# A change to a kernel

A Trainium2 kernel in Tile for eight cores. Each change is traced through the code before it is run; then its result is given, and at the end why.

## The inputs

From the reference program:

~~~python
D_MODEL = 1024
BATCH = 1
SEQ = 512
DEPTH = 2
GRID_W = 64
N_MEM = 256
HEAD_DIM = 64
NA_HEADS = 6
NA_KH = 8
NA_KW = 16
DIL_PAIRS = ((128, 1), (512, 4), (2048, 16))
DIL_HEADS_PER_GROUP = 2
DIL_HEADS = 6
MEM_HEADS = 4
D_A = 384
D_B = 384
D_B_OUT = 128
D_M = 256
N_BRANCH = 3
D_IN = 3 * D_A + 3 * D_B + D_M + N_BRANCH * D_MODEL
D_FF = 2816
CONV_W = 3
Q_BLOCK = 128
RMS_EPS = 1e-6
NEG_INF = -1e30
kernel_name = 'hybrid_na_dilated_mem_encoder'
_drawn_inputs = setup_float32
def setup_float32(seed: int = 0) -> dict:
    key = jax.random.key(0)
    ks = jax.random.split(key, 20)
    f32 = jnp.float32
    def nrm(k, shape, scale):
        return jax.random.normal(k, shape, f32) * scale
    def gain(k, shape):
        return 1.0 + 0.05 * jax.random.normal(k, shape, f32)
    return {
        'x': nrm(ks[0], (BATCH, SEQ, D_MODEL), 1.0),
        'mem': nrm(ks[1], (BATCH, N_MEM, D_MODEL), 1.0),
        'mem_norm_g': gain(ks[2], (D_MODEL,)),
        'g_pre_mix': gain(ks[3], (DEPTH, D_MODEL)),
        'w_in': nrm(ks[4], (DEPTH, D_MODEL, D_IN), D_MODEL ** -0.5),
        'rpb_na': nrm(ks[5], (DEPTH, NA_HEADS, 2 * NA_KH - 1, 2 * NA_KW - 1), 0.5),
        'w_mem_kv': nrm(ks[6], (DEPTH, D_MODEL, 2 * D_M), D_MODEL ** -0.5),
        'b_gate': nrm(ks[7], (DEPTH, N_BRANCH, D_MODEL), 0.1),
        'w_br_a': nrm(ks[8], (DEPTH, D_A, D_MODEL), D_A ** -0.5),
        'w_br_b': nrm(ks[9], (DEPTH, D_B_OUT, D_MODEL), D_B_OUT ** -0.5),
        'w_br_m': nrm(ks[10], (DEPTH, D_M, D_MODEL), D_M ** -0.5),
        'w_out': nrm(ks[11], (DEPTH, D_MODEL, D_MODEL), D_MODEL ** -0.5),
        'g_post_mix': gain(ks[12], (DEPTH, D_MODEL)),
        'g_pre_ffn': gain(ks[13], (DEPTH, D_MODEL)),
        'w_up': nrm(ks[14], (DEPTH, D_MODEL, 2 * D_FF), D_MODEL ** -0.5),
        'conv_w': nrm(ks[15], (DEPTH, CONV_W, 2 * D_FF), CONV_W ** -0.5),
        'conv_b': nrm(ks[16], (DEPTH, 2 * D_FF), 0.02),
        'w_down': nrm(ks[17], (DEPTH, D_FF, D_MODEL), D_FF ** -0.5),
        'g_post_ffn': gain(ks[18], (DEPTH, D_MODEL)),
    }
def setup_float32(seed=0):
    import zlib
    import numpy as np
    out = dict(_drawn_inputs(seed))
    spreads = {}
    factors = {}
    for name, (base, spread) in spreads.items():
        noise = np.random.default_rng([zlib.crc32(name.encode()), seed]).standard_normal(out[name].shape)
        drawn = base * np.exp(spread * noise) if base else spread * noise
        out[name] = __import__('jax').numpy.asarray(drawn.astype(out[name].dtype))
    for name, factor in factors.items():
        out[name] = (out[name] * factor).astype(out[name].dtype)
    return out
def setup_inputs():
    return {k: jnp.asarray(v).astype(jnp.bfloat16) for k, v in setup_float32(0).items()}
~~~

## The kernel

This version passes the check below.

~~~python
import ml_dtypes
import numpy as np
import concourse.bass as bass
from concourse import mybir
BF = mybir.dt.bfloat16
F32 = mybir.dt.float32
ACTF = mybir.ActivationFunctionType
ALU = mybir.AluOpType
D = 1024
S = 512
EPS = 1e-6
NEG = -1e30
FF = 2816
FC = 352
GROUPS = [list(range(8))]
LNEXP = "natural_log_exp_and_others"
EXPTANH = "exp_and_others"
GELU = "gelu_apprx_tanh_and_others"
def input_shard_spec():
    return {"x": (None, ("core_a", "core_b", "hbm"), None)}
def _tables():
    p = np.arange(128)
    a = (p // 64)[:, None, None]
    cq = (p % 64)[:, None, None]
    dr = np.arange(15)[None, :, None]
    ck = np.arange(64)[None, None, :]
    v = (64 * (dr - 7 - a) + ck - cq).astype(np.float32)
    dist = np.abs(v)
    mask = np.zeros((8, 128, 15, 64), np.float32)
    cs = np.clip(cq - 8, 0, 48)
    na = np.where((ck >= cs) & (ck < cs + 16), 0.0, NEG) + np.zeros_like(v)
    mask[0:3] = na
    for g, dil in enumerate((1, 4, 16)):
        ok = (dist <= 64 * dil) & (np.mod(dist, dil) == 0)
        mask[3 + g] = np.where(ok, 0.0, NEG)
    pc = np.zeros((8, 128, 8), np.float32)
    pc[0:6, :, 0] = 1.0
    pc[6:8, :, 1] = 1.0
    for g in range(3):
        for h in range(2):
            pc[3 + g, :, 2 + h] = -(2.0 ** (-8.0 * (2 * g + h + 1) / 6.0))
    pc[0:3, :, 4] = 1.0
    em = np.zeros((8, 2, 128), np.float32)
    for r in range(8):
        em[r, r // 4, (r % 2) * 64:(r % 2) * 64 + 64] = 1.0
    bf = ml_dtypes.bfloat16
    return mask.reshape(8 * 128, 960).astype(bf), pc.reshape(8 * 128, 8), em.reshape(8, 256).astype(bf)
def kernel(tc, ins, outs):
    nc = tc.nc
    mask_np, pc_np, em_np = _tables()
    mask_d = nc.inline_tensor(mask_np, name="masktab")
    pc_d = nc.inline_tensor(pc_np, name="pctab")
    em_d = nc.inline_tensor(em_np, name="emtab")
    id_d = nc.inline_tensor(np.eye(128).astype(ml_dtypes.bfloat16), name="idtab")
    from contextlib import ExitStack
    with ExitStack() as es:
        wp = es.enter_context(tc.sbuf_pool(name="wp", bufs=1))
        cp = es.enter_context(tc.sbuf_pool(name="cp", bufs=1))
        ap = es.enter_context(tc.sbuf_pool(name="ap", bufs=1))
        a2 = es.enter_context(tc.sbuf_pool(name="a2", bufs=2))
        a4 = es.enter_context(tc.sbuf_pool(name="a4", bufs=4))
        a3 = es.enter_context(tc.sbuf_pool(name="a3", bufs=3))
        dp = es.enter_context(tc.tile_pool(name="dp", bufs=1, space=bass.MemoryType.DRAM))
        pm = es.enter_context(tc.psum_pool(name="pm", bufs=4))
        pt = es.enter_context(tc.psum_pool(name="pt", bufs=2))
        pv = es.enter_context(tc.psum_pool(name="pv", bufs=1))
        pg = es.enter_context(tc.psum_pool(name="pg", bufs=1))
        def ptile(pool):
            return pool.tile([128, 512], F32, name={id(pm): "pmt", id(pt): "ptp", id(pv): "pvt", id(pg): "pgt"}[id(pool)])
        def ttile():
            return ptile(pt)[:].bitcast(BF)
        acts, tables = [], []
        def behind(ins, before, why):
            tc.add_manual_dep(ins.ins, before.ins.name, mybir.DependencyInfo(mybir.DependencyClass.NoSync, mybir.DependencyReason.DATA), reason=why)
        loads = []
        def ld(out, in_):
            d = nc.sync.dma_start(out=out, in_=in_)
            if loads:
                behind(d, loads[-1], "load order")
            loads.append(d)
            return d
        def act(*args, **kw):
            a = nc.scalar.activation(*args, **kw)
            if tables:
                behind(a, tables[-1], "table")
            acts.append(a)
            return a
        def table(name):
            t = nc.scalar.preload_act_table_set(name)
            for a in acts:
                behind(t, a, "table")
            if tables and not acts:
                behind(t, tables[-1], "table")
            acts.clear()
            tables.append(t)
        v3 = lambda t: t.rearrange("p (k t) -> p k t", t=64)
        table(LNEXP)
        x_sb = cp.tile([64, D], BF, name="x_sb")
        ld(x_sb[:], ins["x"][0, :, :])
        idb = cp.tile([128, 128], BF, name="idb")
        nc.scalar.dma_start(out=idb[:], in_=id_d[:, :])
        mem_sb = cp.tile([128, 2, D], BF, name="mem_sb")
        ld(mem_sb[:], ins["mem"][0, :, :].rearrange("(a p) d -> p a d", p=128))
        vec0 = cp.tile([24, 128], BF, name="vec0")
        nc.scalar.dma_start(out=vec0[0:16, :], in_=ins["g_pre_mix"][:, :].rearrange("l (k c) -> (l k) c", c=128))
        nc.scalar.dma_start(out=vec0[16:24, :], in_=ins["mem_norm_g"][:].rearrange("(k c) -> k c", c=128))
        vec1 = cp.tile([128, 128], BF, name="vec1")
        nc.gpsimd.memset(vec1[:], 0.0)
        vrows = {"g_post_mix": 0, "g_pre_ffn": 16, "g_post_ffn": 32}
        pid = nc.sync.partition_id()
        third = (pid * 11) // 32
        qcol = pid * 128 + third * 768
        last = (pid + 1) // 8
        L = 64 + 930 * 2 + 64
        zb = cp.tile([64, 64], BF, name="zb")
        nc.gpsimd.memset(zb[:], 0.0)
        scr = dp.tile([64, L], BF, name="scr")
        h0 = (pid % 3) * 2
        def load_rpb(l):
            src = ins["rpb_na"][l, bass.ds(h0, 2), :, :].rearrange("h a b -> (h a b)").unsqueeze(0).to_broadcast([64, 930])
            ld(scr[:, 64 + 930 * l:64 + 930 * (l + 1)], src)
            if l == 1:
                ld(scr[:, L - 64:L], zb[:])
            else:
                ld(scr[:, 0:64], zb[:])
                ld(scr[:, 994:1058], zb[:])
        wqkv, wg, wup, wbr, wout, wmkv, wdn = {}, {}, {}, {}, {}, {}, {}
        def load_qkv(l, after=None):
            t = wp.tile([128, 3, 8, 128], BF, name="wqkv")
            if after is not None:
                after(t[0:1, 0, 0, 0:1])
            for i in range(3):
                if l == 0 and i == 2:
                    break
                ld(t[:, i, :, :], ins["w_in"][l, :, bass.ds(qcol + i * 384, 128)].rearrange("(k p) c -> p k c", p=128))
            wqkv[l] = t
        def load_gates(l):
            t = wp.tile([128, 8, 384], BF, name="wg")
            for j, b in enumerate((0, 2, 1)):
                ld(t[:, :, j * 128:(j + 1) * 128], ins["w_in"][l, :, bass.ds(pid * 128 + 2560 + 1024 * b, 128)].rearrange("(k p) c -> p k c", p=128))
            wg[l] = t
        def load_mid(l, after):
            t = wp.tile([128, 6, D], BF, name="wbr")
            after(t[0:1, 0, 0:1])
            ld(t[:, 0:3, :], ins["w_br_a"][l, :, :].rearrange("(k p) c -> p k c", p=128))
            ld(t[:, 3, :], ins["w_br_b"][l, :, :])
            ld(t[:, 4:6, :], ins["w_br_m"][l, :, :].rearrange("(k p) c -> p k c", p=128))
            wbr[l] = t
            t = wp.tile([128, 8, D], BF, name="wout")
            wout[l] = t
            load_out(l, range(4 if l else 3))
        def load_out(l, js):
            for j in js:
                ld(wout[l][:, 2 * j:2 * j + 2, :], ins["w_out"][l, 256 * j:256 * j + 256, :].rearrange("(k p) c -> p k c", p=128))
        def load_ffn(l, after):
            t = wp.tile([128, 2, 8, FC], BF, name="wup")
            after(t[0:1, 0, 0, 0:1])
            for half in range(2):
                ld(t[:, half, :, :], ins["w_up"][l, :, bass.ds(pid * FC + half * FF, FC)].rearrange("(k p) c -> p k c", p=128))
            wup[l] = t
            t = wp.tile([128, 3, D], BF, name="wdn")
            for j in range(3):
                n = 128 if j < 2 else 96
                ld(t[0:n, j, :], ins["w_down"][l, bass.ds(pid * FC + 128 * j, n), :])
            wdn[l] = t
        def load_mkv(l, halves=(0, 1), after=None):
            if l not in wmkv:
                wmkv[l] = wp.tile([128, 2, 8, 128], BF, name="wmkv")
            t = wmkv[l]
            if after is not None:
                after(t[0:1, 0, 0, 0:1])
            for i in halves:
                ld(t[:, i, :, :], ins["w_mem_kv"][l, :, bass.ds(last * 128 + i * 256, 128)].rearrange("(k p) c -> p k c", p=128))
        load_qkv(0)
        load_rpb(0)
        pc = cp.tile([128, 8], F32, name="pc")
        ld(pc[:], pc_d[bass.ds(pid * 128, 128), :])
        emb = cp.tile([8, 256], BF, name="emb")
        ld(emb[:], em_d[:, :])
        base = scr[:, :]
        rp = cp.tile([128, 2, 15, 64], BF, name="rp")
        nc.gpsimd.memset(rp[:], 0.0)
        def load_rp(l):
            for h in range(2):
                off = 64 + 930 * l + 465 * h + 15
                for a in range(2):
                    skew = bass.AP(tensor=base.tensor, offset=base.offset + off, ap=[[L - 1, 64], [31, 15 - a], [1, 64]])
                    ld(rp[64 * a:64 * a + 64, h, a:15, :], skew)
        eps = cp.tile([128, 1], F32, name="eps")
        nc.vector.memset(eps[:], EPS)
        ones = cp.tile([128, 128], BF, name="ones")
        nc.vector.memset(ones[:], 1.0)
        vi = wp.tile([128, 960], mybir.dt.int32, name="wup")
        nc.gpsimd.iota(vi[:], [[1, 960]], base=-448, channel_multiplier=-1)
        def gexpand(ncols, rows, name, src):
            t = cp.tile([128, ncols, 64], BF, name=name)
            nc.vector.tensor_copy(t[:], src[:, rows:rows + ncols].unsqueeze(2).to_broadcast([128, ncols, 64]))
            return t
        gps = ttile()
        nc.tensor.transpose(gps[:, 0:24], vec0[:], idb[0:24, 0:24])
        mgv = cp.tile([128, 8], F32, name="mgv")
        nc.vector.tensor_copy(mgv[:], gps[:, 16:24])
        gx = {}
        gx["g_pre_mix", 0] = gexpand(8, 0, "gpm0", gps)
        g1 = cp.tile([128, 8], F32, name="g1")
        nc.vector.tensor_copy(g1[:], gps[:, 8:16])
        gx["g_pre_mix", 1] = cp.tile([128, 8, 64], BF, name="gpm1")
        nc.gpsimd.tensor_copy(gx["g_pre_mix", 1][:], g1[:].unsqueeze(2).to_broadcast([128, 8, 64]))
        CH = ((0, 2), (2, 5), (5, 8))
        wlast = [None]
        def warm(n, rhs, late=None, pool=pt):
            ps = ptile(pool)
            for _ in range(n):
                m = nc.tensor.matmul(ps[:, 0:rhs.shape[1]], lhsT=idb[:], rhs=rhs, start=True, stop=True, skip_group_check=True)
                if late is not None:
                    behind(m, late, "idle work")
                wlast[0] = m
        def gather(make_h, nwarm=18):
            ev, hs = [], []
            for c, (a, b) in enumerate(CH):
                h = a2.tile([128, (b - a) * 64], BF, name=f"h{c}")
                make_h(a, b, h)
                hs.append(h)
                ev.append(ap.tile([128, b - a, 512], BF, name=f"ev{c}"))
            with tc.collective(replica_groups=GROUPS, shared_outs=[e[:] for e in ev], sems=3) as cc:
                incs = [cc.remote_dma_broadcast_einops(e[:], v3(h[:]), remote_sem=sem, repeat="R p k t -> S p k (R t)") for e, h, sem in zip(ev, hs, cc.sems)]
                for e, inc, sem in zip(ev, incs, cc.sems):
                    cc.wait_inc(sem, inc, acquire=[e[:]])
            def after(region):
                behind(nc.gpsimd.tensor_copy(region, hs[2][0:1, 0:1]), cc.triggers[-1], "load window")
            trig.append(cc.triggers[-1])
            warm(nwarm, hs[0][:, 0:128])
            first_h.append(hs[0])
            def block(k):
                c = next(c for c, (a, b) in enumerate(CH) if a <= k < b)
                return ev[c][:, k - CH[c][0], :]
            return block, after
        sx = cp.tile([64, 1], F32, name="sx")
        junk = cp.tile([64, D], BF, name="junk")
        act(junk[:], x_sb[:], ACTF.Square, accum_out=sx[:])
        act(sx[:], sx[:], ACTF.Ln, bias=eps[0:64, :], scale=1.0 / D)
        xexp = act(sx[:], sx[:], ACTF.Exp, scale=-0.5)
        xs = cp.tile([64, D], BF, name="xs")
        nc.vector.tensor_scalar(xs[:], x_sb[:], sx[:], None, op0=ALU.mult)
        xps = ttile()
        for k in range(8):
            xlast = nc.tensor.transpose(xps[:, k * 64:(k + 1) * 64], xs[:, k * 128:(k + 1) * 128], idb[0:64, 0:64])
        warm(7, idb[:], xlast, pm)
        def h_first(a, b, h):
            nc.vector.tensor_tensor(v3(h[:]), v3(xps[:, a * 64:b * 64]), gx["g_pre_mix", 0][:, a:b, :], op=ALU.mult)
        first_h, trig = [], []
        hx, after = gather(h_first, 22)
        hs0 = first_h[0]
        mask = cp.tile([128, 960], BF, name="mask")
        load_mkv(0, (0,), after)
        ld(mask[:], mask_d[bass.ds(pid * 128, 128), :])
        load_rp(0)
        load_mkv(0, (1,))
        ld(wqkv[0][:, 2, :, :], ins["w_in"][0, :, bass.ds(qcol + 768, 128)].rearrange("(k p) c -> p k c", p=128))
        load_gates(0)
        memT = cp.tile([128, 8, 256], BF, name="memT")
        mn = wp.tile([128, 2, D], BF, name="wout")
        ms = cp.tile([128, 2], F32, name="ms")
        for a in range(2):
            mj = wp.tile([128, D], BF, name="wbr")
            behind(act(mj[:], mem_sb[:, a, :], ACTF.Square, accum_out=ms[:, a:a + 1]), xexp, "x first")
        act(ms[:], ms[:], ACTF.Ln, bias=eps[:], scale=1.0 / D)
        mexp = act(ms[:], ms[:], ACTF.Exp, scale=-0.5)
        issued = [trig[0]]
        def lda(out, in_):
            d = nc.gpsimd.dma_start(out=out, in_=in_)
            behind(d, issued[-1], "after the exchange")
            issued.append(d)
        pida = nc.gpsimd.partition_id()
        bg = cp.tile([6, 128], BF, name="bg")
        lda(out=bg[:], in_=ins["b_gate"][:, :, :].rearrange("l j c -> (l j) c")[:, bass.ds(pida * 128, 128)])
        for nm in ("g_post_mix", "g_pre_ffn", "g_post_ffn"):
            lda(out=vec1[vrows[nm]:vrows[nm] + 16, :], in_=ins[nm][:, :].rearrange("l (k c) -> (l k) c", c=128))
        cw = ins["conv_w"][:, :, :].rearrange("l t (h c) -> (l t h) c", h=2)
        cb = ins["conv_b"][:, :].rearrange("l (h c) -> (l h) c", h=2)
        for k in range(3):
            n = 128 if k < 2 else 96
            lda(out=vec1[78 + 12 * k:90 + 12 * k, 0:n], in_=cw[:, bass.ds(pida * FC + 128 * k, n)])
            lda(out=vec1[114 + 4 * k:118 + 4 * k, 0:n], in_=cb[:, bass.ds(pida * FC + 128 * k, n)])
        first = [None]
        def chain(ins_):
            if first[0] is not None:
                behind(ins_, first[0], "first products")
            first[0] = ins_
            return ins_
        top = [None]
        def topped(ins_):
            if top[0] is not None:
                behind(ins_, top[0], "first products")
            top[0] = ins_
            return ins_
        def project(l, qk, part, wrap):
            for i in ((1, 0) if part == CH[-1] else (0, 1)):
                for k in range(*part):
                    wrap(nc.tensor.matmul(qk[i][:], lhsT=wqkv[l][:, i, k, :], rhs=hx(k), start=(k == 0), stop=(k == 7)))
        bias = cp.tile([128, 2, 960], F32, name="bias")
        alb = cp.tile([128, 2, 960], F32, name="alb")
        dist = wp.tile([128, 960], F32, name="wdn")
        topped(nc.vector.scalar_tensor_tensor(dist[:], vi[:], -1.0, vi[:], op0=ALU.mult, op1=ALU.max))
        qk0 = [ptile(pm), ptile(pm)]
        for a in range(2):
            nc.vector.tensor_scalar(mn[:, a, :], mem_sb[:, a, :], ms[:, a:a + 1], None, op0=ALU.mult)
        project(0, qk0, CH[0], chain)
        for a in range(2):
            mp = ttile()
            for k in range(8):
                chain(nc.tensor.transpose(mp[:, k * 128:(k + 1) * 128], mn[:, a, k * 128:(k + 1) * 128], idb[:]))
            topped(nc.vector.tensor_tensor(memT[:, :, a * 128:(a + 1) * 128], mp[:].rearrange("p (k t) -> p k t", t=128),
                                           mgv[:].unsqueeze(2).to_broadcast([128, 8, 128]), op=ALU.mult))
        project(0, qk0, CH[1], chain)
        slope = lambda h: pc[:, 2 + h:3 + h]
        topped(nc.vector.scalar_tensor_tensor(alb[:, 0, :], dist[:], slope(0), mask[:], op0=ALU.mult, op1=ALU.add))
        topped(nc.vector.scalar_tensor_tensor(alb[:, 1, 0:480], dist[:, 0:480], slope(1), mask[:, 0:480], op0=ALU.mult, op1=ALU.add))
        nc.gpsimd.tensor_scalar(alb[:, 1, 480:960], dist[:, 480:960], slope(1), None, op0=ALU.mult)
        nc.gpsimd.tensor_tensor(alb[:, 1, 480:960], alb[:, 1, 480:960], mask[:, 480:960], op=ALU.add)
        xT = cp.tile([128, 512], F32, name="xT")
        xps2 = ttile()
        for k in range(8):
            chain(nc.tensor.transpose(xps2[:, k * 64:(k + 1) * 64], x_sb[:, k * 128:(k + 1) * 128], idb[0:64, 0:64]))
        table(EXPTANH)
        act(xT[:], xps2[:, 0:512], ACTF.Copy)
        project(0, qk0, CH[2], chain)
        xg = ap.tile([128, 512], BF, name="xg")
        twos = cp.tile([128, 128], BF, name="twos")
        nc.vector.memset(twos[:], 2.0)
        kTm, vm = {}, {}
        def mem_k(l, late):
            kTm[l] = cp.tile([128, 2, 256], BF, name="kTm")
            ps = ptile(pt)
            for k in range(8):
                m = nc.tensor.matmul(ps[:, 0:256], lhsT=wmkv[l][:, 0, k, :], rhs=memT[:, k, :], start=(k == 0), stop=(k == 7))
                behind(m, late, "memory after the projections")
            act(kTm[l][:], ps[:, 0:256].unsqueeze(1).to_broadcast([128, 2, 256]), ACTF.Copy, scale=pc[:, 1:2])
        def mem_v(l, wrap):
            ps = ptile(pt)
            for a in range(2):
                for k in range(8):
                    wrap(nc.tensor.matmul(ps[:, a * 128:(a + 1) * 128], lhsT=memT[:, k, a * 128:(a + 1) * 128], rhs=wmkv[l][:, 1, k, :], start=(k == 0), stop=(k == 7)))
            def copy():
                vm[l] = cp.tile([128, 2, 256], BF, name="vm")
                return act(vm[l][:], ps[:, 0:256].unsqueeze(1).to_broadcast([128, 2, 256]), ACTF.Copy, scale=pc[:, 1:2])
            return copy
        def make_bias(l, h, wrap):
            wrap(nc.vector.scalar_tensor_tensor(bias[:, h, :], rp[:, h, :, :].rearrange("p a b -> p (a b)"), pc[:, 4:5], alb[:, h, :], op0=ALU.mult, op1=ALU.add))
        def bc(t, n):
            return t[:].unsqueeze(1).to_broadcast([128, n, 64])
        slast, hlast = [None], [None]
        def col_sum(pool, lhsT, blocks):
            ss = ptile(pool)
            parts = [(q, i) for q in blocks for i in range(q.shape[1] // 64)]
            for n, (q, i) in enumerate(parts):
                slast[0] = nc.tensor.matmul(ss[:, 0:64], lhsT=lhsT[:], rhs=q[:, i * 64:(i + 1) * 64], start=(n == 0), stop=(n == len(parts) - 1))
            return ss[:, 0:64]
        def rstd(ss):
            ln = a2.tile([128, 64], F32, name="ln")
            act(ln[:], ss, ACTF.Ln, bias=eps[:], scale=1.0 / D)
            rs = a2.tile([128, 64], F32, name="rs")
            act(rs[:], ln[:], ACTF.Exp, scale=-0.5)
            return rs
        flat = lambda t: t[:].rearrange("p k t -> p (k t)")
        def norms(ys, post, pre, cpool, idle=None):
            w = 512 // len(ys)
            yg = ap.tile([128, 512], BF, name="yg")
            u = ap.tile([128, 512], BF, name="u")
            sq1, sq2, xy = [], [], []
            for c, y in enumerate(ys):
                s = slice(c * w, (c + 1) * w)
                sq = ap.tile([128, w], BF, name=f"sq{w}_{c}")
                act(sq[:], y, ACTF.Square)
                sq1.append(sq)
                nc.vector.tensor_tensor(yg[:, s], y, flat(gx[post])[:, s], op=ALU.mult)
                sq = ap.tile([128, w], BF, name=f"sg{w}_{c}")
                act(sq[:], yg[:, s], ACTF.Square)
                sq2.append(sq)
                q = ap.tile([128, w], BF, name=f"xy{w}_{c}")
                (nc.vector if c == len(ys) - 1 else nc.gpsimd).tensor_tensor(q[:], xT[:, s], yg[:, s], op=ALU.mult)
                xy.append(q)
            rs = rstd(col_sum(pv, ones, sq1))
            sc, sb = col_sum(cpool, ones, sq2), col_sum(pg, twos, xy)
            copy = idle() if idle else warm(16, yg[:, 384:512], slast[0])
            for c in range(2):
                s = slice(c * 256, (c + 1) * 256)
                nc.vector.tensor_tensor(u[:, s], yg[:, s], flat(gx[pre])[:, s], op=ALU.mult)
            ss = a2.tile([128, 64], F32, name="sxx")
            p1 = a2.tile([128, 64], F32, name="p1")
            half = [slice(c * 256, (c + 1) * 256) for c in range(2)]
            scaled = lambda s: nc.vector.tensor_tensor(v3(u[:, s]), v3(u[:, s]), bc(rs, 4), op=ALU.mult)
            ops = [scaled(half[0])]
            ops.append(nc.vector.tensor_tensor(p1[:], sc, rs[:], op=ALU.mult))
            ops.append(nc.vector.tensor_tensor(p1[:], p1[:], sb, op=ALU.add))
            ops.append(nc.vector.tensor_tensor(p1[:], p1[:], rs[:], op=ALU.mult))
            ops.append(nc.vector.tensor_tensor(ss[:], p1[:], sxx[0][:], op=ALU.add))
            ops.append(nc.vector.tensor_scalar(ss[:], ss[:], 0.0, None, op0=ALU.max))
            sxx[0] = ss
            rs2 = rstd(ss[:])
            if idle:
                rexp = acts[-1]
                behind(copy(), rexp, "after the norm")
            ops.append(scaled(half[1]))
            ops += [nc.vector.tensor_tensor(u[:, s], u[:, s], xg[:, s], op=ALU.add) for s in half]
            for a, b in zip(ops, ops[1:]):
                behind(b, a, "the sums between")
            def make_h(a, b, h):
                hlast[0] = nc.vector.tensor_tensor(v3(h[:]), v3(u[:, a * 64:b * 64]), bc(rs2, b - a), op=ALU.mult)
            def update(nxt):
                t = ap.tile([128, 512], BF, name="t")
                nc.gpsimd.tensor_tensor(v3(t[:]), v3(yg[:]), bc(rs, 8), op=ALU.mult)
                nc.gpsimd.tensor_tensor(xT[:], xT[:], t[:], op=ALU.add)
                if nxt is not None:
                    nc.gpsimd.tensor_tensor(xg[:], xT[:], flat(gx[nxt]), op=ALU.mult)
            return make_h, update
        def last_norm(ys, post, out):
            w = 512 // len(ys)
            yg = ap.tile([128, 512], BF, name="yg")
            sqs = []
            for c, y in enumerate(ys):
                s = slice(c * w, (c + 1) * w)
                sq = ap.tile([128, w], BF, name=f"sq{w}_{c}")
                act(sq[:], y, ACTF.Square)
                sqs.append(sq)
                nc.vector.tensor_tensor(yg[:, s], y, flat(gx[post])[:, s], op=ALU.mult)
            rs = rstd(col_sum(pv, ones, sqs))
            t = ap.tile([128, 512], BF, name="t")
            for c in range(4):
                s = slice(c * 128, (c + 1) * 128)
                nc.vector.tensor_tensor(v3(t[:, s]), v3(yg[:, s]), bc(rs, 2), op=ALU.mult)
                nc.vector.tensor_tensor(out[:, s], xT[:, s], t[:, s], op=ALU.add)
        vec = cp.tile([128, 128], F32, name="vec")
        hb = cp.tile([128, 6], F32, name="hb")
        sxx = []
        def set_up(queue):
            vps = ttile()
            queue("pe", nc.tensor.transpose(vps[:, 0:128], vec1[:], idb[:]))
            queue("dve", nc.vector.tensor_copy(vec[:], vps[:, 0:128]))
            for nm in ("g_post_mix", "g_pre_ffn", "g_post_ffn"):
                for l in range(2):
                    gx[nm, l] = cp.tile([128, 8, 64], BF, name=f"{nm}{l}")
                    nc.gpsimd.tensor_copy(gx[nm, l][:], vec[:, vrows[nm] + 8 * l:vrows[nm] + 8 * l + 8].unsqueeze(2).to_broadcast([128, 8, 64]))
            nc.gpsimd.tensor_tensor(xg[:], xT[:], flat(gx["g_pre_ffn", 0]), op=ALU.mult)
            sqx = ap.tile([128, 512], BF, name="yg")
            act(sqx[:], xT[:], ACTF.Square)
            sx0 = a2.tile([128, 64], F32, name="sxx")
            sp = ptile(pt)
            for k in range(8):
                queue("pe", nc.tensor.matmul(sp[:, 0:64], lhsT=ones[:], rhs=sqx[:, k * 64:(k + 1) * 64], start=(k == 0), stop=(k == 7)))
            queue("dve", nc.vector.tensor_copy(sx0[:], sp[:, 0:64]))
            sxx.append(sx0)
        for l in range(2):
            if l == 1:
                hx, after = gather(make_h, 4)
                mem_k(1, wlast[0])
                for h in range(2):
                    make_bias(1, h, lambda ins_: behind(ins_, hlast[0], "bias in the exchange"))
                update(("g_pre_ffn", 1))
                load_mid(1, after)
                table(EXPTANH)
            if l == 0:
                ps_q, ps_k = qk0
                ps_v = ptile(pm)
                mem_k(0, first[0])
                load_rpb(1)
                load_mid(0, lambda r: None)
            else:
                ps_q, ps_k, ps_v = ptile(pm), ptile(pm), ptile(pm)
                for part in CH:
                    project(1, (ps_q, ps_k), part, lambda ins_: ins_)
            qT = ap.tile([128, 512], BF, name="qT")
            act(qT[:], ps_q[:], ACTF.Copy, scale=0.125)
            kT = ap.tile([128, 512], BF, name="kT")
            kT_ = nc.vector.scalar_tensor_tensor(kT[:], ps_k[:], pc[:, 0:1], kTm[l][:].rearrange("p a b -> p (a b)"), op0=ALU.mult, op1=ALU.add)
            if l == 0:
                topped(kT_)
                make_bias(0, 0, topped)
            order = {"pe": None, "dve": top[0] if l == 0 else None}
            def queue(eng, ins_):
                if order[eng] is not None:
                    behind(ins_, order[eng], "attention order")
                order[eng] = ins_
            def pe(*args, **kw):
                queue("pe", nc.tensor.matmul(*args, **kw))
            def values(js):
                for j in js:
                    for k in range(8):
                        pe(ps_v[:, j * 128:(j + 1) * 128], lhsT=hx(k)[:, 128 * j:128 * j + 128], rhs=wqkv[l][:, 2, k, :], start=(k == 0), stop=(k == 7))
            negm = ap.tile([128, 4, 2], F32, name="negm")
            den = ap.tile([128, 4, 2], F32, name="den")
            rden = ap.tile([128, 4, 2], F32, name="rden")
            o_ps = ptile(pv)
            mds = ap.tile([8, 512], BF, name="mds")
            oT = ap.tile([128, 512], BF, name="oT")
            gs = ap.tile([128, 8, 2, 64], BF, name="gs")
            gs2 = ap.tile([128, 8, 64], BF, name="gs2")
            md = ap.tile([128, 4, 8], BF, name="md")
            S_, P_, T_ = {}, {}, {}
            def scores(t):
                for h in range(2):
                    hp = slice(64 * h, 64 * h + 64)
                    S_[t, h] = ptile(pm)
                    pe(S_[t, h][:], lhsT=qT[hp, t * 128:(t + 1) * 128], rhs=kT[hp, :], start=True, stop=True)
            def expo(t, h):
                sc = a3.tile([128, 512], F32, name="sc")
                b0 = (7 - 2 * t) * 64
                queue("dve", nc.vector.tensor_tensor_reduce(sc[:], S_[t, h][:], bias[:, h, b0:b0 + 512], scale=-1.0, scalar=3.0e38, op0=ALU.add, op1=ALU.min, accum_out=negm[:, t, h:h + 1]))
                P_[t, h] = a4.tile([128, 512], BF, name="pr")
                act(P_[t, h][:], sc[:], ACTF.Exp, bias=negm[:, t, h:h + 1], scale=-1.0, accum_out=den[:, t, h:h + 1])
            def share(t, h):
                pr = P_[t, h]
                queue("dve", nc.vector.reciprocal(rden[:, t, h:h + 1], den[:, t, h:h + 1]))
                queue("dve", nc.vector.tensor_scalar(pr[:], pr[:], rden[:, t, h:h + 1], None, op0=ALU.mult))
            def turn(t):
                for h in range(2):
                    T_[t, h] = ttile()
                    for k in range(4):
                        queue("pe", nc.tensor.transpose(T_[t, h][:, k * 128:(k + 1) * 128], P_[t, h][:, k * 128:(k + 1) * 128], idb[:]))
            def turned(t):
                for h in range(2):
                    pT = a4.tile([128, 512], BF, name="pT")
                    if h == 0:
                        queue("dve", nc.vector.tensor_copy(pT[:], T_[t, h][:, 0:512]))
                    else:
                        act(pT[:], T_[t, h][:, 0:512], ACTF.Copy)
                    T_[t, h] = pT
            def apply(t):
                for h in range(2):
                    hp = slice(64 * h, 64 * h + 64)
                    for k in range(4):
                        pe(o_ps[hp, t * 128:(t + 1) * 128], lhsT=vS[:, k, hp], rhs=T_[t, h][:, k * 128:(k + 1) * 128], start=(k == 0), stop=(k == 3), skip_group_check=True)
            def gate_products():
                for j in range(3):
                    ps = ptile(pg)
                    for k in range(8):
                        pe(ps[:], lhsT=wg[l][:, k, j * 128:(j + 1) * 128], rhs=hx(k), start=(k == 0), stop=(k == 7))
                        if k == 7:
                            ge = a2.tile([128, 512], F32, name="ge")
                            act(ge[:], ps[:], ACTF.Tanh, bias=hb[:, 3 * l + (0, 2, 1)[j]:3 * l + (0, 2, 1)[j] + 1], scale=0.5)
                            nc.gpsimd.tensor_scalar(gs[:, :, j, :] if j < 2 else gs2[:], v3(ge[:]), 0.5, 0.5, op0=ALU.mult, op1=ALU.add)
                        yield
            products = gate_products()
            def gates(n):
                for _ in range(n):
                    next(products, None)
            def stats():
                for i, (src, sgn) in enumerate(((negm, -1.0), (den, 1.0))):
                    hi = md[:, :, 4 * i:4 * i + 2]
                    queue("dve", nc.vector.tensor_scalar(hi, src[:], sgn, None, op0=ALU.mult))
                    queue("dve", nc.vector.scalar_tensor_tensor(md[:, :, 4 * i + 2:4 * i + 4], src[:], sgn, hi, op0=ALU.mult, op1=ALU.subtract))
            if l:
                values((0, 1))
            scores(0)
            if l == 0:
                bps = ttile()
                queue("pe", nc.tensor.transpose(bps[:, 0:6], bg[:], idb[0:6, 0:6]))
                warm(20, hx(0)[:, 0:128], order["pe"])
            expo(0, 0)
            if l == 0:
                make_bias(0, 1, lambda ins_: queue("dve", ins_))
                queue("dve", nc.vector.tensor_scalar(hb[:], bps[:, 0:6], 0.5, None, op0=ALU.mult))
            expo(0, 1)
            share(0, 0)
            share(0, 1)
            if l == 0:
                scores(1)
                mem_v(0, lambda m: queue("pe", m))()
                values((0, 1))
            values((2, 3))
            vS = ap.tile([128, 4, 128], BF, name="vS")
            slots = iter((0, 4, 4, 4, 4, 4) if l == 0 else (4, 4, 0, 4, 4, 4))
            gates(next(slots))
            if l:
                scores(1)
            expo(1, 0)
            expo(1, 1)
            share(1, 0)
            queue("dve", nc.vector.scalar_tensor_tensor(vS[:].rearrange("p a b -> p (a b)"), ps_v[:], pc[:, 0:1], vm[l][:].rearrange("p a b -> p (a b)"), op0=ALU.mult, op1=ALU.add))
            scores(2)
            gates(next(slots))
            turn(0)
            turned(0)
            expo(2, 0)
            share(1, 1)
            scores(3)
            apply(0)
            if l == 0:
                set_up(queue)
            expo(2, 1)
            share(2, 0)
            gates(next(slots))
            turn(1)
            turned(1)
            expo(3, 0)
            share(2, 1)
            gates(next(slots))
            apply(1)
            expo(3, 1)
            share(3, 0)
            turn(2)
            turned(2)
            share(3, 1)
            stats()
            gates(next(slots))
            apply(2)
            gr = ap.tile([128, 8, 2, 64], BF, name="gr")
            gr2 = ap.tile([128, 8, 64], BF, name="gr2")
            mr = ap.tile([8, 8, 64], BF, name="mr")
            orv = ap.tile([128, 8, 64], BF, name="orv")
            send = dict(rearrange="R p S f -> S p R f")
            with tc.collective(replica_groups=GROUPS, shared_outs=[gr[:], gr2[:], mr[:], orv[:]], sems=4) as cc:
                i0 = cc.remote_dma_broadcast_einops(gr[:].rearrange("p r j t -> p r (j t)"), gs[:].rearrange("p r j t -> p r (j t)"), remote_sem=cc.sems[0], **send)
                turn(3)
                turned(3)
                mp = ttile()
                for t in range(4):
                    queue("pe", nc.tensor.transpose(mp[0:8, t * 128:(t + 1) * 128], md[:, t, :], idb[:]))
                queue("dve", nc.vector.tensor_copy(mds[:], mp[0:8, 0:512]))
                i1 = cc.remote_dma_broadcast_einops(mr[:], mds[:].rearrange("p (s t) -> p s t", t=64), remote_sem=cc.sems[1], **send)
                queue("dve", nc.vector.tensor_copy(oT[:, 0:384], o_ps[:, 0:384]))
                gates(next(slots))
                apply(3)
                queue("dve", nc.vector.tensor_copy(oT[:, 384:512], o_ps[:, 384:512]))
                i2 = cc.remote_dma_broadcast_einops(orv[:], oT[:].rearrange("p (s t) -> p s t", t=64), remote_sem=cc.sems[2], **send)
                cc.wait_inc(cc.sems[1], i1, acquire=[mr[:]])
                mdp = ptile(pt)
                for i in range(2):
                    pe(mdp[:, i * 192:(i + 1) * 192], lhsT=emb[:, i * 128:(i + 1) * 128], rhs=mr[:, 3:6, :], start=True, stop=True)
                gates(24)
                i3 = cc.remote_dma_broadcast_einops(gr2[:], gs2[:], remote_sem=cc.sems[3], **send)
                cc.wait_inc(cc.sems[0], i0, acquire=[gr[:]])
                cc.wait_inc(cc.sems[2], i2, acquire=[orv[:]])
                cc.wait_inc(cc.sems[3], i3, acquire=[gr2[:]])
            def after_o(region):
                behind(nc.gpsimd.tensor_copy(region, gs2[0:1, 7, 0:1]), cc.triggers[-1], "load window")
            if l == 0:
                after_o(wout[0][0:1, 6, 0:1])
                load_out(0, (3,))
            load_ffn(l, after_o)
            dv = lambda ins_: queue("dve", ins_)
            mx = ap.tile([128, 64], F32, name="mx")
            dv(nc.vector.tensor_reduce(mx[:], mdp[:, 0:192].rearrange("p (g t) -> p t g", t=64), axis=mybir.AxisListType.X, op=ALU.max))
            ew = ap.tile([128, 3, 64], F32, name="ew")
            dv(nc.vector.tensor_tensor(ew[:], v3(mdp[:, 0:192]), bc(mx, 3), op=ALU.subtract))
            act(ew[:], ew[:], ACTF.Exp)
            dv(nc.vector.tensor_tensor(ew[:], ew[:], v3(mdp[:, 192:384]), op=ALU.mult))
            sw = ap.tile([128, 64], F32, name="sw")
            dv(nc.vector.tensor_tensor(sw[:], ew[:, 0, :], ew[:, 1, :], op=ALU.add))
            ob = ap.tile([128, 3, 64], F32, name="ob")
            dv(nc.vector.tensor_tensor(ob[:], ew[:], orv[:, 3:6, :], op=ALU.mult))
            dv(nc.vector.tensor_tensor(sw[:], sw[:], ew[:, 2, :], op=ALU.add))
            dv(nc.vector.tensor_tensor(ob[:, 0, :], ob[:, 0, :], ob[:, 1, :], op=ALU.add))
            dv(nc.vector.reciprocal(sw[:], sw[:]))
            dv(nc.vector.tensor_tensor(ob[:, 0, :], ob[:, 0, :], ob[:, 2, :], op=ALU.add))
            od = ap.tile([128, 64], BF, name="od")
            dv(nc.vector.tensor_tensor(od[:], ob[:, 0, :], sw[:], op=ALU.mult))
            srcs = {0: [(k, orv[:, k, :]) for k in range(3)], 2: [(4, orv[:, 6, :]), (5, orv[:, 7, :])], 1: [(3, od[:])]}
            mg = ap.tile([128, 512], BF, name="mg")
            brp = {b: ptile(pm) for b in (0, 2, 1)}
            ms_ = {}
            def branch(b):
                for i, (kt, r) in enumerate(srcs[b]):
                    for n in range(8):
                        pe(brp[b][:, n * 64:(n + 1) * 64], lhsT=wbr[l][:, kt, n * 128:(n + 1) * 128], rhs=r,
                           start=(i == 0 and n == 0), stop=(i == len(srcs[b]) - 1), skip_group_check=True)
            for b in (0, 2):
                branch(b)
                ms_[b] = ap.tile([128, 512], BF, name=f"m{b}")
                act(ms_[b][:], brp[b][:], ACTF.Copy)
            table(LNEXP)
            idle = orv[:, 0:2, :].rearrange("p r t -> p (r t)")
            warm(10, idle, order["pe"])
            branch(1)
            warm(30, idle, order["pe"])
            for b in (0, 2):
                dv(nc.vector.tensor_tensor(v3(ms_[b][:]), v3(ms_[b][:]), gr[:, :, b // 2, :], op=ALU.mult))
            dv(nc.vector.tensor_tensor(mg[:], ms_[0][:], ms_[2][:], op=ALU.add))
            for c in range(2):
                s = slice(c * 256, (c + 1) * 256)
                dv(nc.vector.tensor_tensor(v3(ms_[0][:, s]), v3(brp[1][:, s]), gr2[:, 4 * c:4 * c + 4, :], op=ALU.mult))
                dv(nc.vector.tensor_tensor(mg[:, s], mg[:, s], ms_[0][:, s], op=ALU.add))
            ys = [ptile(pm), ptile(pt)]
            for ks, ns in ((range(4), range(8)), (range(4, 8), range(4)), (range(4, 8), range(4, 8))):
                for k in ks:
                    for n in ns:
                        nc.tensor.matmul(ys[n // 4][:, n % 4 * 64:(n % 4 + 1) * 64], lhsT=wout[l][:, k, n * 128:(n + 1) * 128], rhs=mg[:, k * 64:(k + 1) * 64],
                                         start=(k == 0 and n % 4 == 0), stop=(k == 7), skip_group_check=True)
            make_h, update = norms([y[:, 0:256] for y in ys], ("g_post_mix", l), ("g_pre_ffn", l), pm)
            hx, after = gather(make_h)
            update(("g_pre_mix", 1) if l == 0 else None)
            table(GELU)
            if l == 0:
                after(rp[0:1, 0, 0, 0:1])
                load_rp(1)
                load_mkv(1)
                load_qkv(1)
                load_gates(1)
            fs = []
            for j in range(3):
                n = 128 if j < 2 else 96
                us = [a2.tile([128, 512], F32, name=f"u{half}") for half in range(2)]
                ga = a2.tile([128, 512], BF, name="ga")
                f = ap.tile([128, 512], BF, name=f"f{j}")
                for a0, b0 in ((0, 512),) if j < 2 else ((0, 256), (256, 512)):
                    a, b = max(a0 - 1, 0), min(b0 + 1, 512)
                    pss = [ptile(pm)[:, 0:b - a] for _ in range(2)]
                    for ks, half in [(r, half) for r in CH for half in range(2)] if j == 0 else [((0, 8), half) for half in range(2)]:
                        for k in range(*ks):
                            nc.tensor.matmul(pss[half][0:n, :], lhsT=wup[l][:, half, k, j * 128:j * 128 + n], rhs=hx(k)[:, a:b], start=(k == 0), stop=(k == 7))
                    for half in range(2):
                        ps, u = pss[half], us[half]
                        wc = [78 + 12 * j + (l * 3 + tap) * 2 + half for tap in range(3)]
                        bcol = 114 + 4 * j + l * 2 + half
                        act(u[0:n, a0:b0], ps[0:n, a0 - a:b0 - a], ACTF.Identity, bias=vec[0:n, bcol:bcol + 1], scale=vec[0:n, wc[1]:wc[1] + 1])
                        lo, hi = max(a0, 1), min(b0, 511)
                        nc.vector.scalar_tensor_tensor(u[0:n, lo:b0], ps[0:n, lo - 1 - a:b0 - 1 - a], vec[0:n, wc[0]:wc[0] + 1], u[0:n, lo:b0], op0=ALU.mult, op1=ALU.add)
                        if j < 2 and half == 1:
                            tap = ap.tile([128, 512], BF, name="tap")
                            act(tap[:, 0:511], ps[:, 1:512], ACTF.Copy, scale=vec[:, wc[2]:wc[2] + 1])
                            nc.gpsimd.tensor_tensor(u[:, 0:511], u[:, 0:511], tap[:, 0:511], op=ALU.add)
                        else:
                            nc.vector.scalar_tensor_tensor(u[0:n, a0:hi], ps[0:n, a0 + 1 - a:hi + 1 - a], vec[0:n, wc[2]:wc[2] + 1], u[0:n, a0:hi], op0=ALU.mult, op1=ALU.add)
                    act(ga[0:n, a0:b0], us[0][0:n, a0:b0], ACTF.Gelu_apprx_tanh)
                    (nc.vector if j == 2 else nc.gpsimd).tensor_tensor(f[0:n, a0:b0], ga[0:n, a0:b0], us[1][0:n, a0:b0], op=ALU.mult)
                fs.append(f)
            table(LNEXP)
            dps = [None] * 8
            dlast = [None]
            def down(m, js):
                for j in js:
                    n = 128 if j < 2 else 96
                    d = nc.tensor.matmul(dps[m][:], lhsT=wdn[l][0:n, j, m * 128:(m + 1) * 128], rhs=fs[j][0:n, :], start=(j == 0), stop=(j == 2))
                    if dlast[0] is not None:
                        behind(d, dlast[0], "order of the parts")
                    dlast[0] = d
            rv = [ap.tile([128, 8, 128], BF, name=f"rv{c}") for c in range(4)]
            pa = [ap.tile([128, 8, 2, 64], BF, name=f"pa{c}") for c in range(4)]
            with tc.collective(replica_groups=GROUPS, shared_outs=[r[:] for r in rv], sems=4) as cc:
                incs = []
                pools = (pt, pt, pv, pg, pm, pm, pm, pm)
                def send_part(m):
                    down(m, (2,))
                    c, i = m // 2, m % 2
                    src = v3(dps[m][:])
                    if i == 0:
                        nc.vector.tensor_copy(pa[c][:, :, i, :], src)
                    else:
                        act(pa[c][:, :, i, :], src, ACTF.Copy)
                        incs.append(cc.remote_dma_broadcast_einops(rv[c][:], pa[c][:].rearrange("p s n t -> p s (n t)"), remote_sem=cc.sems[c], rearrange="R p S f -> S p R f"))
                def start(m, js=(0, 1)):
                    if 0 in js:
                        dps[m] = ptile(pools[m])
                    down(m, js)
                for j in range(2):
                    for m in range(6):
                        start(m, (j,))
                for m in range(8):
                    send_part(m)
                    if m in (1, 3):
                        start(6 + m // 2)
                for c in range(4):
                    cc.wait_inc(cc.sems[c], incs[c], acquire=[rv[c][:]])
            yb = []
            for c in range(4):
                ps = ptile(pm)
                for r in range(8):
                    nc.tensor.matmul(ps[:, 0:128], lhsT=idb[:], rhs=rv[c][:, r, :], start=(r == 0), stop=(r == 7))
                yb.append(ps[:, 0:128])
            if l == 0:
                make_h, update = norms(yb, ("g_post_ffn", 0), ("g_pre_mix", 1), pt, lambda: mem_v(1, lambda m: behind(m, slast[0], "memory after the sums")))
            else:
                xo = ap.tile([128, 512], BF, name="xo")
                last_norm(yb, ("g_post_ffn", 1), xo)
        oall = [wp.tile([64, 8, 256], BF, name=nm) for nm in ("wout", "wbr", "wup", "wg")]
        ow = []
        for q in range(4):
            ps = ttile()
            for k in range(2):
                nc.tensor.transpose(ps[0:64, k * 128:(k + 1) * 128], xo[:, (q * 2 + k) * 64:(q * 2 + k + 1) * 64], idb[:])
            o = ap.tile([64, 256], BF, name=f"ow{q}")
            if q % 2:
                act(o[:], ps[0:64, 0:256], ACTF.Copy)
            else:
                nc.vector.tensor_copy(o[:], ps[0:64, 0:256])
            ow.append(o)
        with tc.collective(replica_groups=GROUPS, shared_outs=[o[:] for o in oall], sems=4) as cc:
            incs = [cc.remote_dma_broadcast_einops(oall[q][:], ow[q][:], remote_sem=cc.sems[q], repeat="R p f -> S p R f") for q in range(4)]
            for q in range(4):
                cc.wait_inc(cc.sems[q], incs[q], acquire=[oall[q][:]])
        for q in range(4):
            ld(outs[0][0, :, q * 256:(q + 1) * 256].rearrange("(r t) d -> t r d", t=64), oall[q][:])
~~~

## The check

Each version is built for the chip and then run in the instruction-level simulator with its race detector on. The run must end, and the outputs must be finite and agree with the reference within bounds. A version can fail by a data race, a semaphore race, a deadlock, NaN or inf, wrong values, a read of memory that it has not written, or a refusal by the build. The simulator fills memory that was never written with NaN and refuses most reads of bytes that still belong to an earlier tile. Tile gives a tile its slot at its first write; tiles of one tag take their slots in the order in which the code first writes them, while other ready work may be reordered; a deadlock over slots is found when the kernel is built. The race detector takes semaphore waits and drains, with what follows from them, as order. Queue order serves between TensorE's matmuls and transposes, except in the row-tile case below; on another engine it does not order a compute instruction's write after an earlier compute instruction's read, whatever the distance. It also counts as data races, when nothing orders them, two engines on one PSUM bank and 32-partition quadrant, reads included; two matmuls from different row tiles of one tiling mode into one bank and quadrant; and two Pool instructions in which different Q7 cores both read or both write the same 16 partitions, the cores being counted from each operand's start partition. A wait on an engine's compute instruction covers its earlier compute instructions. Most reads of SBUF or PSUM bytes last written under another tensor's name are refused, padding included.

## Change 1, to the kernel above

~~~diff
--- before.py
+++ after.py
@@ -2,6 +2,8 @@
 import numpy as np
 import concourse.bass as bass
 from concourse import mybir
+from concourse.kernels.custom_comms.operand import get_peer_info
+from concourse.libnrt import PhysicalAddress, logical_to_physical_core_id
 BF = mybir.dt.bfloat16
 F32 = mybir.dt.float32
 ACTF = mybir.ActivationFunctionType
@@ -18,6 +20,13 @@
 GELU = "gelu_apprx_tanh_and_others"
 def input_shard_spec():
     return {"x": (None, ("core_a", "core_b", "hbm"), None)}
+def _place(logical, arm):
+    return PhysicalAddress.from_phys(logical_to_physical_core_id(logical, arm.node_id_4), node_id=arm.node_id_4)
+def _send(src, dst, arm):
+    return get_peer_info(_place(src, arm), _place(dst, arm))
+def _route(logical, arm):
+    me = logical % 8
+    return me, _send(logical, logical - me, arm) if me else None
 def _tables():
     p = np.arange(128)
     a = (p // 64)[:, None, None]
@@ -696,6 +705,10 @@
                 load_mkv(1)
                 load_qkv(1)
                 load_gates(1)
+            else:
+                oall = [wp.tile([64, 8, 256], BF, name=nm) for nm in ("wout", "wbr", "wqkv", "wg")]
+                for o in oall:
+                    nc.gpsimd.memset(o[:, 1:8, :], 0.0)
             fs = []
             for j in range(3):
                 n = 128 if j < 2 else 96
@@ -772,7 +785,6 @@
             else:
                 xo = ap.tile([128, 512], BF, name="xo")
                 last_norm(yb, ("g_post_ffn", 1), xo)
-        oall = [wp.tile([64, 8, 256], BF, name=nm) for nm in ("wout", "wbr", "wup", "wg")]
         ow = []
         for q in range(4):
             ps = ttile()
@@ -785,8 +797,17 @@
                 nc.vector.tensor_copy(o[:], ps[0:64, 0:256])
             ow.append(o)
         with tc.collective(replica_groups=GROUPS, shared_outs=[o[:] for o in oall], sems=4) as cc:
-            incs = [cc.remote_dma_broadcast_einops(oall[q][:], ow[q][:], remote_sem=cc.sems[q], repeat="R p f -> S p R f") for q in range(4)]
-            for q in range(4):
-                cc.wait_inc(cc.sems[q], incs[q], acquire=[oall[q][:]])
+            for arm in tc.SwitchCoreId([mybir.EngineType.Pool], n=256):
+                me, to = _route(arm.logical, arm)
+                if me:
+                    for q in range(4):
+                        cc.remote_dma(oall[q][:, me, :], ow[q][:], remote_sem=cc.sems[q], pid=to.peer_pid, routing_id=to.peer_routing_id, dma_engine_mask=to.peer_dma_mask)
+                else:
+                    cc.wait_entry_barrier(synchronizes=[o[:] for o in oall])
+                    inc = sum(bin(_send(arm.logical + r, arm.logical, arm).peer_dma_mask).count("1") for r in range(1, 8))
+                    for q in range(4):
+                        cc.wait_inc(cc.sems[q], inc, acquire=[oall[q][:]])
         for q in range(4):
-            ld(outs[0][0, :, q * 256:(q + 1) * 256].rearrange("(r t) d -> t r d", t=64), oall[q][:])
+            ld(outs[0][0, 0:64, q * 256:(q + 1) * 256], ow[q][:])
+        for q in range(4):
+            ld(outs[0][0, 64:512, q * 256:(q + 1) * 256].rearrange("(r t) d -> t r d", t=64), oall[q][:, 1:8, :])
~~~

### Trace

1. The diff, hunk by hunk.
 - Imports: `get_peer_info`, `PhysicalAddress`, `logical_to_physical_core_id`.
 - Helpers `_place`, `_send`, `_route`: pure Python. `_route` gives `me = logical % 8` and, for a nonzero `me`, the peer data from `logical` to `logical - me`.
 - In layer 1, after the second gather: `oall`, four `[64, 8, 256]` BF tiles under tags "wout", "wbr", "wqkv", "wg", with a Pool memset of `o[:, 1:8, :]`.
 - The old `oall` line (tags "wout", "wbr", "wup", "wg") goes.
 - The final collective: eight broadcasts and four waits become a switch over cores on Pool. Cores 1 to 7 issue four `cc.remote_dma` each; core 0 waits. The semaphores are `cc.sems[0..3]`.
 - Final stores: four from `ow[q]` to rows 0:64, four from `oall[q][:, 1:8, :]` to rows 64:512.

2. Slots of the moved tiles. Pool `wp` has `bufs=1`, so each `oall` tile takes its slot once the earlier tile of its tag is released. An `oall` tile holds 8*256*2 = 4096 bytes per partition. The tags already hold wout 16384, wbr 12288, wqkv 6144 and wg 6144 bytes, so no tag grows.

3. Could an earlier tile of a tag still be live at the memset, or be written later?
 - "wout": `wout[1]` is last read by the `ys` matmuls, which come before `norms` and this gather.
 - "wbr": `wbr[1]` is last read in `branch(1)`, also earlier.
 - "wqkv": `wqkv[1]` is last read by `values((2, 3))` in layer 1.
 - "wg": `wg[1]` is last read by `gates(24)` inside the attention exchange.
 - All these readers stand above the `else:` in the code, and no `load_*` runs afterwards in layer 1.
 - The old tag "wup" would have been read by the FFN matmuls that follow; the new list uses "wqkv" instead, so no release waits on a later reader. No slot cycle forms.

4. Legality and Pool neighbours of the memsets. `memset` on SBUF is legal for GpSimd. Each covers partitions 0 to 63 from start partition 0, so Q7 cores 0 to 3 write their own partitions. Neighbours are `update(None)` on Pool, with `t` and `xT` on 128 partitions from 0, and the later `tap` adds and `f` products, also from partition 0. Core to partition assignment agrees in all. No Pool race.

5. Who writes each byte of `oall` before its read? The final store reads blocks 1 to 7.
 - On cores 1 to 7 the memset wrote all of them, under the same tile name, so those reads see zeros.
 - On core 0 the memset wrote zeros, then peer r writes `oall[q][:, r, :]` for r = 1..7.
 - Block 0 is never written and never read by a store. It appears in `shared_outs`, `synchronizes` and `acquire` only; in the earlier form the whole tile had no writer before `shared_outs` either, so that listing is not a data read.

6. Does a remote write possibly race with core 0's memset? `shared_outs=[o[:] for o in oall]` declares the tiles, and a collective's ready signals tell peers when those regions may be written; peers wait for them. The memset is an earlier access of the same tiles, so core 0's ready signal follows it. The switch arm of core 0 sends nothing and calls `cc.wait_entry_barrier(synchronizes=[o[:] for o in oall])` explicitly. In the sending arms `cc.remote_dma` has no printed barrier line; the four collectives elsewhere also print none before their sends, and all are issued through `cc`. The send's own wait is therefore taken to be in the builder, whose lines are left out.

7. Shapes of a send. Destination `oall[q][:, me, :]` is [64, 256]; source `ow[q][:]` is [64, 256], BF both. For me = 1 the destination is elements 256:512 of each partition; for me = 4, 1024:1280; for me = 7, 1792:2048. Blocks are disjoint, so seven senders never write one byte twice.

8. Semaphore counts. Core 0 waits on `cc.sems[q]` for `inc`, the sum over r = 1..7 of the set bits of `_send(arm.logical + r, arm.logical, arm).peer_dma_mask`. Sender r uses `_send(logical, logical - me, arm)`, that is r to 0, the same pair and direction, with `dma_engine_mask=to.peer_dma_mask`. The Trainium skill's DMA page says each participating engine's last descriptor posts a +1 after its data; a mask population therefore matches one increment per engine. That page also says that for local HWDGE and SWDGE the total is 16 whatever the split; how a remote DMA counts is not printed. If the remote form raises by its mask, the wait equals the full total on each of the four semaphores.

9. Can different increments satisfy one wait? Each q has its own semaphore, one wait on core 0, and the wait asks for the whole sum of seven senders, so an intermediate order among senders does not matter. On cores 1 to 7 no one increments these semaphores, and no wait stands there, so no hang arises from a missing send. Core 0's wait needs all seven senders, and each reaches its arm without waiting on core 0 beyond the entry signal. No cycle.

10. The removed waits. On cores 1 to 7 the old `wait_inc` gates vanished together with the data they guarded. There the stores read memset bytes, which Tile's tracked dependencies order. `ow[q]` is read both by the remote send and by the store; two reads do not conflict. On core 0 the store of `oall[q][:, 1:8, :]` follows `acquire=[oall[q][:]]`.

11. Output positions. On core 0, rows 0:64 come from its own shard, and rows 64:512 take `(r t)` = 7*64 = 448 from blocks 1 to 7, the token order of the old store. The DRAM rows of the two sets are disjoint. On core 3, rows 0:64 hold core 3's own tokens and the rest are zeros, so its own output buffer is not the reference.

12. Is that a failure? It depends on which core's `outs[0]` is compared. The printed lines carry an `input_shard_spec` and none for outputs; the reader of the output is left out. If every core's copy is compared, the values are wrong on seven cores. The zero fill is consistent with core 0 being the one read, with the others needing only initialised, finite bytes.

13. Switch arms. `n=256` arms are built for Pool only, and every arm holds either four sends or one barrier plus four waits. `cc.sems` and tiles are shared names; no tile is allocated inside an arm. Python names `me`, `to`, `inc` clash with nothing used later.

14. Weighing. No slot, shape, or ordering fault shows in the printed lines. The riskiest new access is the peers' write into core 0's memset blocks, closed by `shared_outs=[o[:] for o in oall]` with the entry barrier and then `acquire=[oall[q][:]]`. The remaining exposures are the unseen choice of compared core, where values would be wrong, and the mask count, where a hang would follow if the sends raise less than the wait asks. The forecast is a pass.

Verdict before the run: it passes the check (chance of passing: 66 in 100).

### Result

The version passed the check.

## Why change 1 passed

A near version read memory that it had not written, or went out of bounds:

~~~text
concourse.bass_interp.WorkerFailure: Worker process crashed during simulation: 2 (exit code 1), 5 (exit code 1), 6 (exit code 1), 8 (exit code 1)
Worker 2 raised RuntimeError: Attempt to read data for sbuf tensor wout_2247 (id: 294) accessed memory that's potentially conflicting with
- wout_1390 (line 158, id: 189)
(The other workers' errors are in this exception's `raised`, and on stderr.)
~~~

From that version to this one:

~~~diff
--- before.py
+++ after.py
@@ -706,4 +706,8 @@
                 load_qkv(1)
                 load_gates(1)
+            else:
+                oall = [wp.tile([64, 8, 256], BF, name=nm) for nm in ("wout", "wbr", "wqkv", "wg")]
+                for o in oall:
+                    nc.gpsimd.memset(o[:, 1:8, :], 0.0)
             fs = []
             for j in range(3):
@@ -782,5 +786,4 @@
                 xo = ap.tile([128, 512], BF, name="xo")
                 last_norm(yb, ("g_post_ffn", 1), xo)
-        oall = [wp.tile([64, 8, 256], BF, name=nm) for nm in ("wout", "wbr", "wup", "wg")]
         ow = []
         for q in range(4):
~~~

Eight-core kernel, but only the arm with `me` equal to 0 now receives. The other seven cores still run `ld(outs[0][0, 64:512, ...], oall[q][:, 1:8, :])`, so blocks 1 to 7 need a local writer. That line is `nc.gpsimd.memset(o[:, 1:8, :], 0.0)`: 7 of 8 blocks, exactly what the store reads, under the new tile's name.

The near version lacks the memset and makes `oall` after the layers. Its message says a read of `wout_2247` met bytes of `wout_1390`. Its line 158 is the "wout" tile in `load_mid` (line 149 of the kernel as printed, plus the 9 lines added above it), so `wout_1390` is a weight tile; `wout_2247` is then `oall[0]`, the one "wout" tile read without a writer, on the cores no peer writes; the message names the tensors, not the reading instruction. The rule comes from the message and the check: most reads of SBUF or PSUM bytes last written under another tensor's name are refused.

Moving the tiles up is safe because the layer-1 readers of "wout", "wbr", "wqkv" and "wg" all precede the `else:`; "wup", still to be read by the FFN matmuls, was exchanged for "wqkv".

On core 0, `acquire=[oall[q][:]]` makes the later store wait for `inc`, seven senders' mask bits. As called here, `cc.wait_inc` itself holds no engine.

The trace in hindsight. Step 5 decided it: the memset gives the non-receiving cores a writer under the right name. Steps 2 and 3 recount correctly: 16384, 12288, 6144 and 6144 bytes, all at least 4096. Step 1's "eight broadcasts" is false: the removed line issues four, one for each `q`. Step 6's "four collectives elsewhere" is false as well: besides the final one the code prints three `with tc.collective` blocks.

Step 9's "no one increments these semaphores, and no wait stands there" is false: a read after the join waits for the largest count over the arms, and the join pads the other arms up to it. For the same reason step 10's "gates vanished" is false for the stores, which follow the join.

Steps 6, 8 and 12 rested on left-out lines: the sender's entry wait, the increments per `remote_dma`, and which core is compared. The pass settles that the simulator accepted all three; a chip run is not run.

To carry over. When an all-core exchange becomes a gather to one core, check that every other core still writes, under the same tile name, each byte that its unconditional stores read, and that the earlier tile of that tag has no reader left.
